# A change to a kernel

A Trainium2 kernel in raw Bass. Each change is traced through the code before it is run; then its result is given, and at the end why.

## The inputs

From the reference program:

~~~python
D_MODEL = 1024
BATCH = 1
SEQ = 512
DEPTH = 1
HEAD_DIM = 64
A_HEADS = 8
DIL_PATTERNS = ((128, 1), (512, 4), (2048, 16))
DIL_BLOCK = 128
B_HEADS = 8
B_KV_HEADS = 2
B_GROUP = B_HEADS // B_KV_HEADS
CMP_LEN = 32
CMP_STRIDE = 16
CMP_HIDDEN = 128
SEL_BLOCK = 64
SEL_TOPN = 16
SEL_Q_CHUNK = 64
CMP_OVERLAP = (1.0, 2.0, 2.0, 2.0, 1.0)
WIN_LEN = 512
WIN_BLOCK = 128
N_BRANCH = 3
REL_BUCKETS = 32
REL_MAX_DIST = 2048
N_HEADS_TOTAL = A_HEADS + B_HEADS
FFN_HIDDEN = ((-(-8 * D_MODEL // 3)) + 255) // 256 * 256
RMS_EPS = 1e-6
A_WIDTH = A_HEADS * HEAD_DIM
B_WIDTH = B_HEADS * HEAD_DIM
KV_WIDTH = B_KV_HEADS * HEAD_DIM
GATE_WIDTH = B_HEADS * N_BRANCH
IN_SPLITS = (A_WIDTH, A_WIDTH, A_WIDTH, B_WIDTH, KV_WIDTH, KV_WIDTH, KV_WIDTH, KV_WIDTH, KV_WIDTH, KV_WIDTH, GATE_WIDTH)
IN_WIDTH = sum(IN_SPLITS)
SCALE = HEAD_DIM ** -0.5
DEPTH_2 = 2
GRID_W = 64
CTX_LEN = 256
AXIS_DIM = HEAD_DIM // 2
ROPE_THETA = 10000.0
EPS = 1e-6
Q_BLOCK = 128
N_MOD = 6
GLA_HEADS = 4
def setup_inputs(seed=0):
    out = dict(first_inputs(seed))
    for name, value in second_inputs(seed + 1).items():
        if name != "x":
            out[name + "_2"] = value
    return out
def setup_inputs(seed=0):
    import zlib
    import numpy as np
    out = dict(_drawn_inputs(seed))
    spreads = {}
    factors = {'norm1_g': 4.904,
     'rel_bias': 3.523,
     'cmp_k_b1': 8.0,
     'cmp_v_b1': 5.941,
     'norm2_g': 3.127,
     'norm_mix_2': 5.705,
     'norm_ffn_2': 3.452,
     'gla_gate_b_2': 4.685,
     'gla_out_norm_2': 8.0,
     'att_q_norm_2': 8.0,
     'att_k_norm_2': 8.0,
     'swa_sink_2': 8.0,
     'swa_q_norm_2': 8.0,
     'swa_k_norm_2': 8.0,
     'router_group_b_2': 7.654,
     'router_expert_b_2': 7.583}
    for name, (base, spread) in spreads.items():
        noise = np.random.default_rng([zlib.crc32(name.encode()), seed]).standard_normal(out[name].shape)
        drawn = base * np.exp(spread * noise) if base else spread * noise
        out[name] = jnp.asarray(drawn.astype(out[name].dtype))
    for name, factor in factors.items():
        out[name] = (out[name] * factor).astype(out[name].dtype)
    return out
~~~

## The kernel

This version passes the check below. Parts that the changes do not touch are left out, as marked.

~~~python
from contextlib import ExitStack
import numpy as np
import concourse.bass as bass
from concourse import mybir
F32 = mybir.dt.float32
U8, U32, I32 = mybir.dt.uint8, mybir.dt.uint32, mybir.dt.int32
ALU = mybir.AluOpType
ACT = mybir.ActivationFunctionType
AXX = mybir.AxisListType.X
P = 128
D = 1024
DK = D // P
SEQ, CTX = 512, 256
ST, CT = SEQ // P, CTX // P
NT = ST + CT
# ... lines 16 to 19 left out
IN_W = 3 * 512 + 512 + 6 * 128 + 24
AQ, AK, AV, BQ = 0, 512, 1024, 1536
KC, VC, KSL, VSL, KW, VW, GL = (2048 + 128 * i for i in range(7))
CMP_LEN, CMP_STRIDE, CMP_HID = 32, 16, 128
NCMP = SEQ // CMP_STRIDE - 1
FFN = 2816
BUCKETS, MAX_DIST = 32, 2048
ROW = 640
# ... lines 28 to 33 left out
NEXP, NGRP, EXH = 16, 4, 256
# ... lines 35 to 38 left out
def _t5_bucket(dist):
    half = BUCKETS // 2
# ... lines 41 to 83 left out
class Tally:
    def __init__(self, sem):
        self.sem, self.total = sem, 0
    def reserve(self, n):
        base = self.total
        self.total += n
        return base
class Chain:
    def __init__(self, eng, sem):
        self.eng, self.sem, self.n = eng, sem, 0
# ... lines 94 to 99 left out
class Banks:
    def __init__(self, k, owners, first=0, count=8, lane=0):
        self.k, self.owners, self.first, self.count = k, owners, first, count
        self.full_sem, self.taken_sems = k.lanes[lane]
        self.full = self.full_sem.reserve(len(owners))
        self.base = {e: self.taken_sems[e].reserve(sum(o == e for o in owners)) for e in ("act", "dve")}
    def bank(self, u):
        return self.k.ps[:, self.first + u % self.count, :]
    def may_fill(self, pe, u):
        if u >= self.count:
            self.taken(pe, u - self.count)
    def taken(self, eng, v):
        o = self.owners[v]
        eng.wait_ge(self.taken_sems[o].sem, self.base[o] + self.owners[:v + 1].count(o))
    def filled(self, ins):
        ins.then_inc(self.full_sem.sem, 1)
    def await_full(self, eng, u):
        eng.wait_ge(self.full_sem.sem, self.full + u + 1)
    def take(self, u, ins):
        ins.then_inc(self.taken_sems[self.owners[u]].sem, 1)
# ... lines 120 to 122 left out
    def __init__(self, k):
        self.k = k
    def tensor(self, pe):
        pass
    def vector(self, dve, ch):
        pass
    def scalar(self, act, ch):
        pass
# ... lines 131 to 133 left out
    def __init__(self, k, *parts):
        super().__init__(k)
        self.parts = parts
    def tensor(self, pe):
        for s in self.parts:
            s.tensor(pe)
    def vector(self, dve, ch):
        for s in self.parts:
            s.vector(dve, ch)
    def scalar(self, act, ch):
        for s in self.parts:
            s.scalar(act, ch)
# ... lines 146 to 148 left out
def alternate(n):
    return ["act" if i % 2 else "dve" for i in range(n)]
class Ring:
    def __init__(self, k):
        self.k, self.loads, self.next = k, [], 0
        self.landed_at, self.count = [], [0] * SLOTS
# ... lines 155 to 160 left out
    def slot(self, n):
        return self.k.ring[:, n % SLOTS, :]
    def await_landed(self, pe, n):
        pe.wait_ge(self.k.landed[n % SLOTS], self.landed_at[n])
# ... lines 165 to 181 left out
def plan_columns(k, w, k0, kn, c0, cn):
    src = w[k0 * P:(k0 + kn) * P, c0:c0 + cn].rearrange("(c p) n -> p c n", p=P)
    return k.rg.plan([(lambda s: s[:, 0:kn * cn].rearrange("p (c n) -> p c n", c=kn), src)])
class Linear(Stage):
    def __init__(self, k, lhs, nk, w, width, tiles, take, owners=None, rows=P):
        super().__init__(k)
        self.lhs, self.tiles, self.take_fn, self.nk, self.rows = lhs, tiles, take, nk, rows
        self.blocks = []
        for c0 in range(0, width, 512):
            cn = min(512, width - c0)
            slots = [(k0, min(4, nk - k0), plan_columns(k, w, k0, min(4, nk - k0), c0, cn)) for k0 in range(0, nk, 4)]
            self.blocks.append((c0, cn, slots))
        n = len(self.blocks) * len(tiles)
        self.banks = Banks(k, owners or alternate(n))
    def tensor(self, pe):
        k, u0 = self.k, 0
        for c0, cn, slots in self.blocks:
# ... lines 199 to 215 left out
    def _take(self, eng, name, ch):
        u = 0
        for c0, cn, _ in self.blocks:
            for t in self.tiles:
                if self.banks.owners[u] == name:
                    self.banks.await_full(eng, u)
                    self.banks.take(u, self.take_fn(eng, name, ch, t, c0, cn, self.banks.bank(u)[:, 0:cn]))
                u += 1
    def vector(self, dve, ch):
        self._take(dve, "dve", ch)
    def scalar(self, act, ch):
        self._take(act, "act", ch)
def copy(eng, name, out, src, scale=None):
    if name == "act":
        return eng.activation(out, src, ACT.Copy, scale=1.0 if scale is None else scale)
    if scale is None:
        return eng.tensor_copy(out, src)
    return eng.tensor_scalar(out, src, scale, None, ALU.mult)
class Norm(Stage):
    def __init__(self, k, sets, banks=8):
        super().__init__(k)
        self.sets = sets
        self.tiles = [t for ts, _, _ in sets for t in ts]
        self.units = [(i, c) for i in range(len(sets)) for c in range(DK)]
        self.banks = Banks(k, alternate(len(self.units)), 0, banks)
        self.sq = k.norm_squares.reserve(len(self.tiles))
        self.rt = k.norm_roots.reserve(1)
        self.hn = k.norm_rows.reserve(len(self.tiles))
    def scalar(self, act, ch):
        k = self.k
        for i, t in enumerate(self.tiles):
            act.activation(k.HN[:, t, :], k.X[:, t, :], ACT.Square,
                           accum_out=k.ss[:, t:t + 1]).then_inc(k.norm_squares.sem, 1)
        act.wait_ge(k.norm_mean.sem, self.mean + 1)
        t0, t1 = self.tiles[0], self.tiles[-1] + 1
        act.activation(k.ss2[:, t0:t1], k.ss2[:, t0:t1], ACT.Sqrt).then_inc(k.norm_roots.sem, 1)
        self._take(act, "act")
# ... lines 253 to 273 left out
    def _take(self, eng, name):
# ... lines 275 to 289 left out
def norm_stage(k, sets, banks=8):
# ... lines 291 to 293 left out
class Transposes(Stage):
    def __init__(self, k, units):
        super().__init__(k)
        self.units = units
        self.banks = Banks(k, alternate(len(units)))
    def tensor(self, pe):
        for u, (src, rows, tiles, dst, scale) in enumerate(self.units):
            self.banks.may_fill(pe, u)
            for j, t in enumerate(tiles):
                last = pe.transpose(self.banks.bank(u)[0:rows, j * P:(j + 1) * P], src(t), self.k.ident[:, :])
            self.banks.filled(last)
    def _take(self, eng, name):
        for u, (src, rows, tiles, dst, scale) in enumerate(self.units):
            if self.banks.owners[u] == name:
                self.banks.await_full(eng, u)
                self.banks.take(u, copy(eng, name, dst, self.banks.bank(u)[0:rows, 0:len(tiles) * P], scale))
    def vector(self, dve, ch):
        self._take(dve, "dve")
    def scalar(self, act, ch):
        self._take(act, "act")
class PairAttention(Stage):
    def __init__(self, k, packs, width, off_p, off_t, sbufs, tbanks, loads=None, side=None):
# ... lines 316 to 319 left out
        self.units = [(pi, ui, u) for pi, pk in enumerate(packs) for ui, u in enumerate(pk["units"])]
# ... lines 321 to 323 left out
        owners, self.chunks, self.rb = [], [[] for _ in self.units], {}
# ... lines 325 to 348 left out
        self.add = k.packs_added.reserve(sum(not pk["first"] for pk in packs))
# ... lines 350 to 383 left out
    def tensor(self, pe):
        k, N = self.k, len(self.units)
        for i in range(N + 3):
            if i < N:
# ... lines 388 to 395 left out
                else:
                    n, at = u["n"], 0
                    half = n // 2 if n > 512 else 512
                    for kT, kn in u["keys"]:
                        done = 0
# ... lines 401 to 447 left out
                    for a in range(self.packs[pi]["tiles"]):
# ... lines 449 to 472 left out
                    m = 2 * self.packs[pi]["tiles"]
# ... lines 474 to 483 left out
                act.activation(self.raw(pi), self.split(pi, self.O(self.packs[pi]["tiles"] * P)),
                               ACT.Copy).then_inc(k.out_taken.sem, 1)
        if self.side:
            self.side.scalar_end(act)
    def _copies(self, eng, name, j):
        if not 0 <= j < len(self.units):
            return
        rows = NCMP if self.units[j][2]["cmp"] else P
        for c, h, b0, bn in self.chunks[j]:
            if self.t.owners[c] == name:
                self.t.await_full(eng, c)
# ... lines 495 to 498 left out
    def vector(self, dve, ch):
# ... lines 500 to 503 left out
        for i in range(N + 4):
            if i < N:
# ... lines 506 to 511 left out
                if i >= 2:
                    dve.wait_ge(k.psum_full.sem, self.t.full + self.chunks[i - 2][-1][0] + 1)
# ... lines 514 to 525 left out
                else:
                    for h in range(2):
                        c = 2 * ui + h
                        bias = u["bias"](h) if u["bias"] is not None else k.zeros[:, 0:n]
                        sink = self.packs[pi]["sink"]
# ... lines 531 to 535 left out
                    m = self.packs[pi]["tiles"]
# ... lines 537 to 541 left out
                if u.get("frees"):
                    dve.wait_ge(k.scores_topped.sem, self.s_top + 2 * i + 2)
                    dve.drain().then_inc(k.bias_used.sem, 1)
# ... lines 545 to 547 left out
            if pi is not None:
                pk = self.packs[pi]
                r = self.rb[pi]
                self.t.await_full(dve, r)
                dve.wait_ge(k.out_taken.sem, self.o_out + pi + 1)
                raw = self.raw(pi)
                self.t.take(r, dve.tensor_tensor(raw, self.split(pi, self.t.bank(r)[:, 0:pk["tiles"] * P]), raw, ALU.mult))
                self.t.taken(dve, r)
                dve.drain().then_inc(k.packs_scaled.sem, 1)
            pi = self.ended(i - 1)
            if pi is not None:
                pk = self.packs[pi]
                m = 2 * pk["tiles"]
# ... lines 561 to 571 left out
                if pk["gate"] is not None:
# ... lines 573 to 575 left out
                    ins = dve.tensor_tensor(rd3, rd3, pk["gate"], ALU.mult)
                ins.then_inc(k.recips_done.sem, 1)
            self._copies(dve, "dve", i - 1)
    def gpsimd(self, pool, ch):
# ... lines 580 to 583 left out
        for q, heads in enumerate(self.loads):
# ... lines 585 to 588 left out
            for h, src in enumerate(heads):
                pool.dma_start(k.bias[:, q % 2, h, :], src).then_inc(k.bias_landed[q % 2].sem, 16)
# ... lines 591 to 599 left out
class Load(Stage):
    def __init__(self, k, pairs):
        super().__init__(k)
        self.pairs = pairs
        self.base = k.small_landed.reserve(16 * len(pairs))
    def gpsimd(self, pool, ch):
        for dst, src in self.pairs:
            pool.dma_start(dst, src).then_inc(self.k.small_landed.sem, 16)
        pool.wait_ge(self.k.small_landed.sem, self.base + 16 * len(self.pairs))
class ModStart(Stage):
    def __init__(self, k):
        super().__init__(k)
        self.clear = k.step_done.reserve(1)
    def vector(self, dve, ch):
        k = self.k
        dve.memset(k.sc[:, :, :], 0.0).then_inc(k.step_done.sem, 1)
        ch.step(dve.memset(k.modb, 0.0))
    def scalar(self, act, ch):
# ... lines 618 to 628 stand in the diff
        self.k, self.dram, self.bank, self.hooks = k, dram, bank, hooks
        n = len(self.ROUNDS)
        self.slots = []
        for i, (l, r) in enumerate(self.ROUNDS):
            for c in range(DK):
                src = A["mod_w_2"][l][c * P:(c + 1) * P, 2048 * r:2048 * (r + 1)]
# ... lines 635 to 642 left out
        self.turned, self.taken = k.mods_turned.reserve(n), k.mods_taken.reserve(n)
# ... lines 644 to 652 left out
    def tensor(self, pe, hook):
# ... lines 654 to 658 left out
        for i, c in self.steps(hook):
            if c < DK:
                n = self.slots[DK * i + c]
                if c == 0 and i:
                    pe.wait_ge(k.mods_taken.sem, self.taken + i)
                k.rg.await_landed(pe, n)
# ... lines 665 to 669 left out
                else:
                    last.then_inc(k.mods_full.sem, 1)
                    pe.drain().then_inc(k.weights_used, 1)
# ... lines 673 to 677 left out
    def vector(self, dve, ch, hook):
# ... lines 679 to 681 left out
        for i, c in self.steps(hook):
# ... lines 683 to 690 left out
            elif c == DK:
                dve.wait_ge(k.mods_turned.sem, self.turned + i + 1)
# ... lines 693 to 695 left out
                if r == 2:
                    dve.wait_ge(k.mods_taken.sem, self.taken + i + 1)
# ... lines 698 to 714 left out
class BiasRows(Stage):
    def __init__(self, k, table, hot, buf):
        super().__init__(k)
        self.table, self.hot, self.buf = table, hot, buf
        self.banks = Banks(k, ["dve"] * 4, 6, 2, lane=1)
        self.units = [(s, c0, min(512, ROW - c0)) for s in range(2) for c0 in (0, 512)]
    def tensor(self, pe):
        for u, (s, c0, cn) in enumerate(self.units):
            self.banks.may_fill(pe, u)
            self.banks.filled(pe.matmul(self.banks.bank(u)[0:8, 0:cn], self.table[:, 8 * s:8 * s + 8],
                                        self.hot[:, s, c0:c0 + cn], start=True, stop=True))
    def vector(self, dve, ch):
        for u, (s, c0, cn) in enumerate(self.units):
            self.banks.await_full(dve, u)
            self.banks.take(u, dve.tensor_copy(self.buf[:, s, c0:c0 + cn], self.banks.bank(u)[0:8, 0:cn]))
class BiasSpread(Stage):
    def __init__(self, k, buf, dram, spread):
        super().__init__(k)
        self.buf, self.dram, self.spread = buf, dram, spread
        self.stored = k.small_landed.reserve(16)
    def gpsimd(self, pool, ch):
        pool.dma_start(self.dram.rearrange("(a h) n -> h a n", a=2), self.buf).then_inc(self.k.small_landed.sem, 16)
        pool.wait_ge(self.k.small_landed.sem, self.stored + 16)
        rows = bass.AP(tensor=self.dram.tensor, offset=self.dram.offset, ap=[[ROW, 16], [0, P], [1, ROW]])
        pool.dma_start(self.spread, rows).then_inc(self.k.bias_spread, 16)
class Compress(Stage):
# ... lines 741 to 743 left out
        self.slots = []
# ... lines 745 to 754 left out
        self.hid = k.cmphid
    def tensor(self, pe):
        k = self.k
        for i in range(2):
            pe.wait_ge(k.step_done.sem, self.blk_ready + i + 1)
            for half in range(2):
                n = self.slots[2 * i + half]
                k.rg.await_landed(pe, n)
                w = k.rg.slot(n).rearrange("p (l h) -> p l h", l=16)
# ... lines 764 to 770 stand in the diff
        pe.wait_ge(k.gates_done.sem, self.hid_done + 2)
        for g in range(2):
            last = pe.matmul(k.ps[64 * g:64 * g + 64, 4, 0:NCMP], k.w2[:, 0, :], self.hid[:, 0, g * NCMP:(g + 1) * NCMP],
                             start=True, stop=True)
        last.then_inc(k.psum_full.sem, 1)
        for g in range(2):
# ... lines 777 to 783 stand in the diff
            pos = k.posT[:, :].unsqueeze(1)
# ... lines 785 to 790 stand in the diff
        dve.tensor_copy(k.vcmp[0:NCMP, :], k.ps[0:NCMP, 5, 0:2 * HD])
    def scalar(self, act, ch):
        k = self.k
# ... lines 794 to 815 stand in the diff
        self.zw, self.parts, self.tmp, self.rope = zw, parts, tmp, rope
        self.asked = k.norm_mean.reserve(len(parts))
        self.got = k.norm_roots.reserve(len(parts))
    def scalar(self, act, ch):
        k = self.k
        for i in range(len(self.parts)):
            act.wait_ge(k.norm_mean.sem, self.asked + i + 1)
            self.scalar_part(act, i)
# ... lines 824 to 827 left out
    def vector(self, dve, ch):
        k = self.k
        for i in range(len(self.parts)):
            self.vector_part(dve, ch, i)
# ... lines 832 to 834 left out
        for tiles, c0, heads, groups in self.parts[i:i + 1]:
# ... lines 836 to 873 left out
class OddIn(Stage):
    def __init__(self, k, lhs, w, gains, tmp, rope):
        super().__init__(k)
        self.lhs = lhs
        allt, seq = list(range(NT)), list(range(ST))
        self.blocks = [(c0, cn, ts, [plan_columns(k, w, k0, 4, c0, cn) for k0 in (0, 4)])
                       for c0, cn, ts in ((OK_, 256, allt), (OQ, 512, seq), (OQ + 512, 512, seq))]
        self.units = [(b, t) for b, x in enumerate(self.blocks) for t in x[2]]
        self.banks = Banks(k, ["act"] * len(self.units))
# ... lines 883 to 885 left out
    def tensor(self, pe):
        k = self.k
        for u, (b, t) in enumerate(self.units):
            c0, cn, ts, slots = self.blocks[b]
            if t == ts[0]:
                for s in slots:
                    k.rg.await_landed(pe, s)
# ... lines 893 to 897 left out
            if t == ts[-1]:
                pe.drain().then_inc(k.weights_used, 2)
    def scalar(self, act, ch):
        k = self.k
        z = k.Zb(OD_W)
        for u, (b, t) in enumerate(self.units):
            c0, cn = self.blocks[b][0:2]
            self.banks.await_full(act, u)
# ... lines 906 to 913 left out
    def vector(self, dve, ch):
        for i in range(len(self.heads.parts)):
            self.banks.taken(dve, NT - 1 + i)
            self.heads.vector_part(dve, ch, i)
class RowNorm(Stage):
    def __init__(self, k, tiles, gain):
        super().__init__(k)
        self.tiles, self.gain = tiles, gain
        self.sq = k.norm_squares.reserve(len(tiles))
        self.mean = k.norm_mean.reserve(1)
        self.rt = k.norm_roots.reserve(1)
    def scalar(self, act, ch):
        k = self.k
        for t in self.tiles:
            act.activation(k.HN[:, t, :], k.X[:, t, :], ACT.Square,
                           accum_out=k.ss[:, t:t + 1]).then_inc(k.norm_squares.sem, 1)
        act.wait_ge(k.norm_mean.sem, self.mean + 1)
        n = len(self.tiles)
        act.activation(k.ss2[:, 0:n], k.ss2[:, 0:n], ACT.Sqrt).then_inc(k.norm_roots.sem, 1)
# ... lines 933 to 942 left out
class EvenIn(Stage):
# ... lines 944 to 947 left out
        self.heads, self.pairs = heads, pairs
# ... lines 949 to 952 left out
        self.blocks = [(c0, cn, [plan_columns(k, w, k0, 4, c0, cn) for k0 in (0, 4)])
                       for c0, cn in ((EQ, 512), (EK, 256), (GV, 512), (GR, 512))]
# ... lines 955 to 964 left out
        self.at = {x: n for n, x in enumerate(keys)}
# ... lines 966 to 971 left out
    def half(self, x, h, side):
# ... lines 973 to 975 left out
    def tensor(self, pe):
# ... lines 977 to 983 left out
        pe.drain().then_inc(k.weights_used, 2)
# ... lines 985 to 1030 left out
    def units(self, pe, n):
        k = self.k
        for x in range(self.unit, self.unit + n):
            b, t = x // NT, x % NT
            c0, cn, slots = self.blocks[b]
# ... lines 1036 to 1098 left out
        before = [self.ORDER[d].index(t) for d in range(2)]
# ... lines 1100 to 1120 left out
        for i, (src, dst, ts, scale) in enumerate(self.pairs):
# ... lines 1122 to 1126 left out
    def head_copies(self, act, which):
        for i in which:
            src, dst, ts, scale = self.pairs[i]
# ... lines 1130 to 1142 left out
        ch.step(act.activation(k.gE, k.gE, ACT.Exp, scale=-1.0))
        ch.wait()
        act.activation(k.gE, k.gE, ACT.Ln, bias=1.0).then_inc(k.gla_logs.sem, 1)
# ... lines 1146 to 1156 left out
        act.activation(k.gKD, k.gKD, ACT.Exp, scale=1.0 / 16.0).then_inc(k.gla_exp.sem, 1)
        act.activation(k.gQD, k.gb, ACT.Exp, scale=1.0 / 16.0).then_inc(k.gla_exp.sem, 1)
# ... lines 1159 to 1188 left out
        act.activation(x, x, ACT.Exp, scale=1.0 / 16.0).then_inc(k.gla_exp.sem, 1)
    def copies(self, act, n):
        z = self.k.Zb(EV_W)
        for x in range(self.copied, self.copied + n):
            b, t = x // NT, x % NT
            c0, cn, _ = self.blocks[b]
# ... lines 1195 to 1263 left out
    def score_copies(self, dve, lv):
        k = self.k
        for v in range(NT):
# ... lines 1267 to 1270 left out
            if lv < 0:
                eye = k.ident[:, :].unsqueeze(1).to_broadcast((P, 4, P))
                ins = dve.scalar_tensor_tensor(acc, ps, 2.0, eye, ALU.mult, ALU.mult)
# ... lines 1274 to 1292 left out
    def state_sums(self, dve, ch, i):
        k = self.k
        for d in range(2):
# ... lines 1296 to 1301 left out
            for p in range(2):
                ins = dve.scalar_tensor_tensor(k.gS[:, d, i, p, :], k.gS[:, d, i - 1, p, :], k.gdecay[:, d, p * NT + t:p * NT + t + 1],
# ... lines 1304 to 1341 left out
    def __init__(self, k, pairs):
        super().__init__(k)
        self.pairs = pairs
        self.base = k.gate_rows.reserve(16 * len(pairs))
    def gpsimd(self, pool, ch):
        for dst, src in self.pairs:
            pool.dma_start(dst, src).then_inc(self.k.gate_rows.sem, 16)
    def vector(self, dve, ch):
        dve.wait_ge(self.k.gate_rows.sem, self.base + 16 * len(self.pairs))
# ... lines 1351 to 1353 left out
        self.l, self.tiles, self.rows_out = l, tiles, rows
        self.banks = Banks(k, ["dve"] * len(tiles), 0, 6)
        self.rows = Banks(k, ["act"] * (2 * len(tiles)), 6, 2, lane=1)
# ... lines 1357 to 1365 left out
        for dst, src in loads:
# ... lines 1367 to 1459 left out
    def __init__(self, k, n):
        super().__init__(k)
        self.n, self.m = n, pairs_bound(n * P)
        self.banks = Banks(k, ["dve"] * 3)
        self.hot = k.step_done.reserve(2)
        self.ready = k.lists_ready.reserve(1)
# ... lines 1466 to 1488 left out
        either, rank, before, tmp = (x[:, 0:n, :] for x in (mo.either, mo.rank, mo.prior, mo.tmp))
        at, at_pair, at_row = (x[:, 0:2 * n] for x in (mo.at, mo.at_pair, mo.at_row))
# ... lines 1491 to 1540 left out
    def __init__(self, k, l, A, router, dispatch, gu_full, y_full):
        self.k, self.w, self.gu_full, self.y_full = k, A["experts"][l], gu_full, y_full
        self.n0 = k.rg.lend(self)
        self.freed, self.lists = router.freed, dispatch.ready
        uses = [len(range(a, NEXP, PLACES)) for a in range(PLACES)]
        self.gu_landed = [t.reserve(32 * n) for t, n in zip(k.gu_landed, uses)]
        self.down_landed = [t.reserve(16 * n) for t, n in zip(k.down_landed, uses)]
        self.ready = k.experts_ready.reserve(2 * NEXP)
# ... lines 1549 to 1580 left out
    def columns(self, e, j, c0, n=512):
        return self.k.places[:, bass.ds(e % PLACES, 1), j, c0:c0 + n].rearrange("p o n -> p (o n)")
class Experts(Stage):
    def __init__(self, k, l, A, router, dispatch, rows, y):
        super().__init__(k)
        self.m, self.rows, self.y, self.router = dispatch.m, rows, y, router
# ... lines 1587 to 1608 left out
    def tensor(self, pe):
        k, w, m = self.k, self.w, self.m
        ps, mo = k.ps, k.mo
# ... lines 1612 to 1635 left out
        before = None
# ... lines 1637 to 1661 left out
        pe.drain().then_inc(k.weights_used, SLOTS)
# ... lines 1663 to 1665 left out
    def scalar(self, act, ch):
        k, mo, ps = self.k, self.k.mo, self.k.ps
# ... lines 1668 to 1692 left out
        def step(b, p, final):
# ... lines 1694 to 1700 left out
            act.activation(mo.silu[:, p, :], ps[:, p, 0:EXH], ACT.Silu).then_inc(self.silu_ready[0], 1)
# ... lines 1702 to 1707 left out
            act.activation(mo.hidT[:, p].rearrange("p c n -> p (c n)"), ps[:, 4 + 3 * p, 0:EXH], ACT.Copy).then_inc(self.hid_out[0], 1)
# ... lines 1709 to 1721 left out
    def vector(self, dve, ch):
        k, mo, ps = self.k, self.k.mo, self.k.ps
# ... lines 1724 to 1746 left out
        def step(b, p, final):
# ... lines 1748 to 1754 left out
            dve.tensor_tensor(mo.hid[:, p, :], ps[:, p, EXH:2 * EXH], mo.silu[:, p, :], ALU.mult).then_inc(self.hid_ready[0], 1)
# ... lines 1756 to 1772 left out
class Combine(Stage):
    def __init__(self, k, tiles, y, out=None):
        super().__init__(k)
        self.tiles, self.y, self.out = tiles, y, out
        n = len(tiles)
        self.stored = k.out_stored.reserve(16 * n if out is not None else 0)
        self.landed = [k.x_landed[p].reserve(32 * ((n + 1 - p) // 2)) for p in range(2)]
        self.half = k.half_done.reserve(n)
        self.done = k.both_done.reserve(n)
    def gpsimd(self, pool, ch):
        k, mo = self.k, self.k.mo
        for i, t in enumerate(self.tiles):
            if i >= 2:
                pool.wait_ge(k.both_done.sem, self.done + i - 1)
# ... lines 1787 to 1792 left out
    def scalar(self, act, ch):
        k, mo = self.k, self.k.mo
        for i, t in enumerate(self.tiles):
            self.rows_landed(act, i)
            if i >= 2:
                act.wait_ge(k.both_done.sem, self.done + i - 1)
            act.activation(mo.sum[:, i % 2, :], mo.yg[:, i % 2, 0, :], ACT.Identity,
                           scale=mo.weight[:, 0, i:i + 1]).then_inc(k.half_done.sem, 1)
# ... lines 1801 to 1805 left out
    def store(self, act, i):
        act.wait_ge(self.k.both_done.sem, self.done + i + 1)
        t = self.tiles[i]
        act.dma_start(self.out[t * P:(t + 1) * P, :], self.k.X[:, t, :]).then_inc(self.k.out_stored.sem, 16)
    def vector(self, dve, ch):
        k, mo = self.k, self.k.mo
        for i, t in enumerate(self.tiles):
            self.rows_landed(dve, i)
            dve.wait_ge(k.half_done.sem, self.half + i + 1)
            g = k.gatebc[:, 0 if t < ST else 1, :]
            acc = mo.sum[:, i % 2, :]
            ch.step(dve.scalar_tensor_tensor(acc, mo.yg[:, i % 2, 1, :], mo.weight[:, 1, i:i + 1], acc, ALU.mult, ALU.add))
            ch.wait()
# ... lines 1819 to 1828 stand in the diff
            for k0 in (0, 4):
                parts = [((lambda s, i=i: s.rearrange("p (c a n) -> p c a n", c=4, a=2)[:, :, i, :]),
# ... lines 1831 to 1870 stand in the diff
        k = K()
        def sb(name, shape, dt=F32):
            return ctx.enter_context(nc.sbuf_tensor(name, shape, dt))
        def sem(name):
            return ctx.enter_context(nc.semaphore(name))
        def tally(name):
            return Tally(sem(name))
        wide = sb("wide", [P, SLOTS * SLOT + DK * NT * P])
        k.ring = wide[:, 0:SLOTS * SLOT].rearrange("p (s n) -> p s n", s=SLOTS)
        k.HT = wide[:, SLOTS * SLOT:SLOTS * SLOT + DK * NT * P].rearrange("p (c n) -> p c n", c=DK)
        k.places = wide[:, 0:PLACES * 3 * SLOT].rearrange("p (a j n) -> p a j n", a=PLACES, j=3)
        k.X = sb("X", [P, NT, D])
        k.Z = sb("Z", [P, NT * EV_W])
        k.T = sb("T", [P, 22 * 512])
        k.ps = ctx.enter_context(nc.psum_tensor("ps", [P, 8, 512], F32))
        k.ident = sb("ident", [P, P])
        k.cmpmask = sb("cmpmask", [P, ST, NCMP])
        k.cmpvalid = sb("cmpvalid", [P, ST])
# ... lines 1889 to 1917 left out
        def Zb(w):
            n = min(NT, NT * EV_W // w)
            return k.Z[:, 0:n * w].rearrange("p (t w) -> p t w", w=w)
        k.Zb = Zb
        T = k.T
        k.HN = T[:, 0:NT * D].rearrange("p (t n) -> p t n", n=D)
        qkT = T[:, 0:14 * SEQ].rearrange("p (b n) -> p b n", n=SEQ)
        k.bias = k.Z[:, 4 * IN_W:4 * IN_W + 2048].rearrange("p (b h n) -> p b h n", b=2, h=2)
# ... lines 1926 to 1933 stand in the diff
        def g4(x):
            return x.rearrange("p (d a n) -> p d a n", d=2, a=2)
        xflat = k.X[:, :, :].rearrange("p t n -> p (t n)")
# ... lines 1937 to 1943 left out
        k.gQD, k.gKD = k.gLR
        k.gkh = T[:, 3072:6144].rearrange("p (d t a n) -> p d t a n", d=2, t=NT, a=2)
        k.gS = T[:, 0:2560].rearrange("p (d i a n) -> p d i a n", d=2, i=5, a=2)
# ... lines 1947 to 1958 stand in the diff
        mo = k.mo = K()
        at = [0]
        def zb(size, pattern=None, **dims):
            x = k.Z[:, at[0]:at[0] + size]
# ... lines 1963 to 1986 left out
        k.weights_used = sem("weights_used")
# ... lines 1988 to 2003 left out
        k.down_landed = [tally(f"down_landed_{i}") for i in range(PLACES)]
        k.gu_copied, k.down_copied = ({n: tally(f"{w}_copied_by_{n}") for n in ("scalar", "vector")} for w in ("gate_up", "down"))
        k.places_free, k.experts_ready = tally("places_free"), tally("experts_ready")
        k.moe_sems = {n: tally("moe_" + n) for n in ("x_transposed", "x_out_act", "x_out_dve", "gu_full", "silu_ready", "hid_ready",
                                                     "hid_transposed", "hid_out", "y_full", "y_out_act", "y_out_dve")}
        k.x_landed = [tally(f"rows_landed_{p}") for p in range(2)]
# ... lines 2010 to 2016 stand in the diff
        k.lanes = [(tally(f"psum_full_{i}"), {"act": tally(f"psum_taken_by_scalar_{i}"), "dve": tally(f"psum_taken_by_vector_{i}")})
                   for i in range(3)]
        k.psum_full = k.lanes[0][0]
        dve_order, act_order, pool_order = sem("vector_order"), sem("scalar_order"), sem("gpsimd_order")
        k.rg = Ring(k)
# ... lines 2022 to 2029 left out
        pairs = [(k.cmpmask[:, :, :], C["cmpmask"]), (k.cmpvalid[:, :], C["cmpvalid"]),
# ... lines 2031 to 2033 left out
                 (k.ggain[:, :], bc(A["gla_out_norm_2"], GDV)), (k.sink[:, :], bc(A["swa_sink_2"], SWA_HEADS)),
                 (k.w2[:, 0, :], A["cmp_k_w2"][0]), (k.w2[:, 1, :], A["cmp_v_w2"][0]), *[(k.gw[32 * j:32 * j + 32, :, :], A["gw"]) for j in range(4)]]
        for i, n in enumerate(("att_q_norm_2", "att_k_norm_2", "swa_q_norm_2", "swa_k_norm_2")):
            pairs.append((k.hgain[:, i, :], bc(A[n], HD)))
        for l in range(2):
            pairs += [(k.rw[:, l, :, 0:4], A["router_group_w_2"][l].rearrange("(c p) n -> p c n", p=P)),
# ... lines 2040 to 2046 stand in the diff
        def gain(i):
            return lambda c: k.gains[:, i, c:c + 1]
        def hT(c, t):
            return k.HT[:, c, t * P:(t + 1) * P]
        def to_z(w, off=0):
            z = k.Zb(w)
            return lambda eng, name, ch, t, c0, cn, ps: copy(eng, name, z[:, t, off + c0:off + c0 + cn], ps)
        def cols(z, c, n=P):
            return lambda t: z[:, t, c:c + n]
        def head_pair(z, c0, r):
# ... lines 2057 to 2072 stand in the diff
        def causal(q, kk, vcol, q0):
            return [dict(cmp=False, n=(i + 1) * P, q=lambda h, i=i: qkT[64 * h:64 * h + 64, q, i * P:(i + 1) * P],
                         keys=[(lambda h: qkT[64 * h:64 * h + 64, kk, :], (i + 1) * P)],
                         bias=lambda h, i=i: k.bias[:, q0 % 2, h, 384 - i * P:512],
# ... lines 2077 to 2084 left out
        for rr in range(4):
            gates = [k.gate3[:, :, 3 * rr + b:3 * rr + b + 13:12] for b in range(3)]
            base = dict(tiles=ST, out=k.HT[:, 4 + rr, 0:SEQ], sink=None, load=len(loads))
# ... lines 2088 to 2097 left out
        def mixT_units(w, starts, tiles):
            zz = k.Zb(w)
            return [(cols(zz, c0), P, ts, k.HT[:, c, cols_of(ts)], None) for c, c0 in enumerate(starts)
                    for ts in ([t for t in tiles if t < ST], [t for t in tiles if t >= ST]) if ts]
        def residual(eng, name, ch, t, c0, cn, ps):
            x = k.X[:, t, c0:c0 + cn]
            return eng.tensor_tensor(x, ps, x, ALU.add)
# ... lines 2105 to 2113 stand in the diff
        def mod_sets(l, w, both):
            m = (0, 3)[w]
            def col(buf, r, at):
                return lambda c: buf[:, at + c, r:r + 1]
# ... lines 2118 to 2121 left out
        def gated_take(gates):
            def fn(eng, name, ch, t, c0, cn, ps):
# ... lines 2124 to 2129 left out
                return eng.drain()
# ... lines 2131 to 2150 left out
        pairs = []
# ... lines 2152 to 2180 left out
        for rr in range(8):
# ... lines 2182 to 2191 left out
            packs.append(dict(units=us, tiles=ST, first=True, out=k.HT[:, rr, 0:SEQ], gate=None,
                              sink=lambda h, rr=rr: k.sink[:, 8 * h + rr:8 * h + rr + 1], sinks=k.sink[:, rr:rr + 9:8]))
# ... lines 2194 to 2196 left out
        def meet(eng, i):
            eng.drain().then_inc(k.stage_done, 1)
# ... lines 2199 to 2201 left out
        def _(sp):
            k.rg.fill(sp)
        @block.tensor
        def _(pe):
# ... lines 2206 to 2209 left out
        def _(dve):
# ... lines 2211 to 2215 left out
        def _(act):
# ... lines 2217 to 2221 left out
        def _(pool):
# ... lines 2223 to 2264 left out
def build(nc, inputs):
    arrays, A, C = {}, {}, {}
    for dst, src, tag in ((A, lay_out(inputs), "in"), (C, shape_constants(), "const")):
        for n, v in src.items():
            arrays[f"{tag}_{n}"] = v
            dst[n] = nc.dram_tensor(f"{tag}_{n}", v.shape, mybir.dt.from_np(v.dtype), kind="ExternalInput").ap()
    out = nc.dram_tensor("out_x", (1, SEQ, D), F32, kind="ExternalOutput").ap()
    scratch = {"bias": nc.dram_tensor("bias_rows", (16, ROW), F32, kind="Internal").ap(),
               "spread": nc.dram_tensor("bias_spread", (16, P, ROW), F32, kind="Internal").ap(),
               "h": [nc.dram_tensor(f"moe_rows_{l}", (n * P, D), F32, kind="Internal").ap() for l, n in enumerate((NT, ST))],
               "y": [nc.dram_tensor(f"moe_out_{l}", (pairs_bound(n * P), P, D), F32, kind="Internal").ap()
                     for l, n in enumerate((NT, ST))],
               "away": nc.dram_tensor("rows_away", (NT * P, D), F32, kind="Internal").ap(),
               "mods": nc.dram_tensor("mod_rows", (2, 2, 6144), F32, kind="Internal").ap()}
    stages = two_blocks(nc, A, C, out, scratch)
    return arrays, stages
def kernel(**inputs):
# ... lines 2282 to 2284 left out
    arrays, _ = build(nc, inputs)
    r = run_bass_kernel_spmd(nc, [arrays], core_ids=[0])
    return r.results[0]["out_x"]
~~~

## The check

Each version is built for the chip and then run in the instruction-level simulator with its race detector on. The run must end, and the outputs must be finite and agree with the reference within bounds. A version can fail by a data race, a semaphore race, a deadlock, NaN or inf, wrong values, a read of memory that it has not written, or a refusal by the build. The simulator fills memory that was never written with NaN and refuses most reads of bytes that still belong to an earlier tile.

## Change 1, to the kernel above

~~~diff
--- before.py
+++ after.py
@@ -618,11 +618,6 @@
         k = self.k
         act.wait_ge(k.step_done.sem, self.clear + 1)
         act.activation(k.sc[:, :, 0:2], k.cc[:, :, :], ACT.Silu).then_inc(k.mods_ready, 1)
-class Masks(Stage):
-    def vector(self, dve, ch):
-        k = self.k
-        dve.tensor_scalar(k.sink[:, :], k.sink[:, :], -1.0, None, ALU.mult)
-        dve.tensor_copy(k.glamask[:, :, :], k.maskf)
 class ModSteps:
     ROUNDS = [(l, r) for l in range(2) for r in range(3)]
     def __init__(self, k, A, dram, bank, hooks):
@@ -764,7 +759,7 @@
                 for l in range(16):
                     for g in range(2):
                         ll = 16 * half + l
-                        last = pe.matmul(k.ps[:, 2 * i + g, 0:NCMP], w[64 * g:64 * g + 64, l, :],
+                        last = pe.matmul(k.ps[:, 4 + 2 * i + g, 0:NCMP], w[64 * g:64 * g + 64, l, :],
                                          self.blk[i][64 * g:64 * g + 64, :, ll], start=(ll == 0), stop=(ll == 31))
                 k.rg.released(last)
             pe.drain().then_inc(k.psum_full.sem, 1)
@@ -777,7 +772,7 @@
             last = pe.matmul(k.ps[0:NCMP, 5, g * HD:(g + 1) * HD], self.hid[:, 1, g * NCMP:(g + 1) * NCMP], k.w2[:, 1, :],
                              start=True, stop=True)
         last.then_inc(k.psum_full.sem, 1)
-    def vector(self, dve, ch):
+    def blocks(self, dve):
         k = self.k
         for i in range(2):
             c16 = self.raw[i].rearrange("p (c l) -> p c l", l=CMP_STRIDE)
@@ -785,6 +780,8 @@
             dve.tensor_tensor(self.blk[i][:, :, 0:16], c16[:, 0:NCMP, :], pos[:, :, 0:16].to_broadcast((P, NCMP, 16)), ALU.add)
             dve.tensor_tensor(self.blk[i][:, :, 16:32], c16[:, 1:NCMP + 1, :], pos[:, :, 16:32].to_broadcast((P, NCMP, 16)), ALU.add)
             dve.drain().then_inc(k.step_done.sem, 1)
+    def taken(self, dve):
+        k = self.k
         dve.wait_ge(k.psum_full.sem, self.kc_full + 1)
         dve.tensor_copy(k.kcmp[:, :], k.ps[:, 4, 0:NCMP])
         dve.wait_ge(k.psum_full.sem, self.kc_full + 2)
@@ -794,22 +791,79 @@
         for i in range(2):
             act.wait_ge(k.psum_full.sem, self.hid_full + i + 1)
             for g in range(2):
-                act.activation(self.hid[:, i, g * NCMP:(g + 1) * NCMP], k.ps[:, 2 * i + g, 0:NCMP],
+                act.activation(self.hid[:, i, g * NCMP:(g + 1) * NCMP], k.ps[:, 4 + 2 * i + g, 0:NCMP],
                                ACT.Gelu_apprx_tanh, bias=k.b1[:, i:i + 1])
             act.drain().then_inc(k.gates_done.sem, 1)
-class Sigmoids(Stage):
-    def __init__(self, k):
+class InProjection(Stage):
+    READY, INSIDE = 2, 3
+    def __init__(self, k, w, blocks, load, compress):
         super().__init__(k)
-        self.done = k.step_done.reserve(1)
+        self.slots, self.units, self.load = [], [], load
+        for b, items in enumerate(blocks):
+            c0, cn = items[0][1], sum(x[2] for x in items)
+            self.slots.append((cn, [plan_columns(k, w, k0, 4, c0, cn) for k0 in (0, 4)]))
+            for kind, at, n, dst, scale in items:
+                self.units += [(b, kind, at - c0, n, t, dst, scale) for t in (range(ST) if kind == "rows" else [0])]
+            if b == self.INSIDE:
+                self.compress = compress()
+        owners = ["act" if dst is None else x for x, (*_, dst, _) in zip(alternate(len(self.units)), self.units)]
+        self.banks = Banks(k, owners, 0, 4, lane=1)
+        self.gated = k.step_done.reserve(1)
+    def last_of(self, b):
+        return max(u for u, x in enumerate(self.units) if x[0] == b)
+    def tensor(self, pe):
+        k = self.k
+        for u, (b, kind, at, n, t, _, _) in enumerate(self.units):
+            cn, slots = self.slots[b]
+            if u == 0 or self.units[u - 1][0] != b:
+                for s in slots:
+                    k.rg.await_landed(pe, s)
+            self.banks.may_fill(pe, u)
+            for c in range(DK):
+                w = k.rg.slot(slots[c // 4])[:, 0:4 * cn].rearrange("p (c n) -> p c n", c=4)[:, c % 4, at:at + n]
+                if kind == "turned":
+                    last = pe.matmul(self.banks.bank(u), w, k.HT[:, c, 0:SEQ], start=(c == 0), stop=(c == DK - 1))
+                else:
+                    last = pe.matmul(self.banks.bank(u)[:, 0:n], k.HT[:, c, t * P:(t + 1) * P], w,
+                                     start=(c == 0), stop=(c == DK - 1))
+            self.banks.filled(last)
+            if u == self.last_of(b):
+                pe.drain().then_inc(k.weights_used, 2)
+                if b == self.INSIDE:
+                    self.compress.tensor(pe)
+    def _take(self, eng, name, u):
+        z = self.k.Zb(IN_W)
+        b, kind, at, n, t, dst, scale = self.units[u]
+        if self.banks.owners[u] != name:
+            return
+        self.banks.await_full(eng, u)
+        if kind == "turned":
+            self.banks.take(u, copy(eng, name, dst, self.banks.bank(u), scale))
+        else:
+            self.banks.take(u, copy(eng, name, z[:, t, scale:scale + n], self.banks.bank(u)[:, 0:n]))
     def scalar(self, act, ch):
         k = self.k
+        for u, x in enumerate(self.units):
+            self._take(act, "act", u)
+            if u == self.last_of(self.INSIDE):
+                self.compress.scalar(act, ch)
         act.activation(k.gate3[:, :, :], k.Zb(IN_W)[:, :, GL:GL + 24], ACT.Sigmoid).then_inc(k.step_done.sem, 1)
     def vector(self, dve, ch):
         k = self.k
-        dve.wait_ge(k.step_done.sem, self.done + 1)
+        for u, x in enumerate(self.units):
+            self._take(dve, "dve", u)
+            if u == self.last_of(self.READY):
+                dve.wait_ge(k.small_landed.sem, self.load.base + 16 * len(self.load.pairs))
+                self.banks.taken(dve, 0)
+                self.banks.taken(dve, 1)
+                self.compress.blocks(dve)
+            if u == self.last_of(self.INSIDE):
+                self.compress.taken(dve)
+        dve.tensor_scalar(k.sink[:, :], k.sink[:, :], -1.0, None, ALU.mult)
+        dve.tensor_copy(k.glamask[:, :, :], k.maskf)
+        dve.wait_ge(k.step_done.sem, self.gated + 1)
         g = k.gate3[:, :, :].rearrange("p t (h b) -> p t h b", b=3)[:, :, :, 0]
-        v = k.cmpvalid[:, :].unsqueeze(2).to_broadcast((P, ST, 8))
-        dve.tensor_tensor(g, g, v, ALU.mult)
+        dve.tensor_tensor(g, g, k.cmpvalid[:, :].unsqueeze(2).to_broadcast((P, ST, 8)), ALU.mult)
 class HeadNorm(Stage):
     def __init__(self, k, zw, parts, tmp, rope):
         super().__init__(k)
@@ -1819,10 +1873,10 @@
             ch.step(dve.tensor_tensor(acc, acc, g, ALU.mult))
             ch.wait()
             dve.tensor_tensor(k.X[:, t, :], k.X[:, t, :], acc, ALU.add).then_inc(k.both_done.sem, 1)
-class Gated(Stage):
-    def __init__(self, k, blocks, tiles):
+class GatedTurned(Stage):
+    def __init__(self, k, blocks, rhs, n, out):
         super().__init__(k)
-        self.tiles = tiles
+        self.rhs, self.n, self.out = rhs, n, out
         self.slots = []
         for pair in blocks:
             s = []
@@ -1831,40 +1885,36 @@
                           w[k0 * P:(k0 + 4) * P, :].rearrange("(c p) n -> p c n", p=P)) for i, w in enumerate(pair)]
                 s.append(k.rg.plan(parts))
             self.slots.append(s)
-        n = self.n = len(blocks) * len(tiles)
-        self.gu = Banks(k, ["dve"] * n)
-        self.silu = k.silu_done.reserve(n)
+        self.chunks = 2 * len(blocks)
+        self.gu = Banks(k, ["act", "dve"] * self.chunks)
     def tensor(self, pe):
-        k, T = self.k, len(self.tiles)
-        for i in range(self.n):
-            j, t = i // T, self.tiles[i % T]
-            s = self.slots[j]
-            if i % T == 0:
+        k = self.k
+        for u in range(2 * self.chunks):
+            s, half, which = self.slots[u // 4], u // 2 % 2, u % 2
+            if u % 4 == 0:
                 k.rg.await_landed(pe, s[0])
                 k.rg.await_landed(pe, s[1])
-            self.gu.may_fill(pe, i)
+            self.gu.may_fill(pe, u)
             for c in range(DK):
-                w = k.rg.slot(s[c // 4]).rearrange("p (c n) -> p c n", c=4)
-                last = pe.matmul(self.gu.bank(i), k.HT[:, c, t * P:(t + 1) * P], w[:, c % 4, :],
-                                 start=(c == 0), stop=(c == DK - 1))
+                w = k.rg.slot(s[c // 4]).rearrange("p (c a n) -> p c a n", c=4, a=2)[:, c % 4, which, half * P:(half + 1) * P]
+                last = pe.matmul(self.gu.bank(u)[:, 0:self.n], w, self.rhs(c), start=(c == 0), stop=(c == DK - 1))
             self.gu.filled(last)
-            if i % T == T - 1:
+            if u % 4 == 3:
                 pe.drain().then_inc(k.weights_used, 2)
     def scalar(self, act, ch):
         k = self.k
-        for i in range(self.n):
-            self.gu.await_full(act, i)
+        for i in range(self.chunks):
+            self.gu.await_full(act, 2 * i)
             if i >= 2:
-                self.gu.taken(act, i - 2)
-            act.activation(k.silub[:, i % 2, :], self.gu.bank(i)[:, 0:EXH], ACT.Silu).then_inc(k.silu_done.sem, 1)
+                self.gu.taken(act, 2 * i - 3)
+            self.gu.take(2 * i, act.activation(k.silub[:, i % 2, 0:self.n], self.gu.bank(2 * i)[:, 0:self.n], ACT.Silu))
     def vector(self, dve, ch):
-        k, T = self.k, len(self.tiles)
-        for i in range(self.n):
-            j, t = i // T, self.tiles[i % T]
-            self.gu.await_full(dve, i)
-            dve.wait_ge(k.silu_done.sem, self.silu + i + 1)
-            self.gu.take(i, dve.tensor_tensor(k.Zb(FFN)[:, t, j * EXH:(j + 1) * EXH], self.gu.bank(i)[:, EXH:2 * EXH],
-                                              k.silub[:, i % 2, :], ALU.mult))
+        k = self.k
+        for i in range(self.chunks):
+            self.gu.await_full(dve, 2 * i + 1)
+            self.gu.taken(dve, 2 * i)
+            self.gu.take(2 * i + 1, dve.tensor_tensor(self.out(i), self.gu.bank(2 * i + 1)[:, 0:self.n],
+                                                      k.silub[:, i % 2, 0:self.n], ALU.mult))
 def two_blocks(nc, A, C, out, scratch):
     ctx = ExitStack()
     with ctx:
@@ -1926,8 +1976,8 @@
         k.zeros = T[:, 9984:10752]
         k.tmp = T[:, 0:2304]
         band = T[:, 10240:11136]
-        k.cmpblk = lambda i: T[:, 8192 + i * 992:8192 + (i + 1) * 992].rearrange("p (n l) -> p n l", l=32)
-        k.cmphid = T[:, 10176:10300].rearrange("p (a n) -> p a n", a=2)
+        k.cmpblk = lambda i: Zb(IN_W)[:, i, 0:992].rearrange("p (n l) -> p n l", l=32)
+        k.cmphid = Zb(IN_W)[:, 3, 0:124].rearrange("p (a n) -> p a n", a=2)
         rawT = T[:, 7168:8192].rearrange("p (a n) -> p a n", a=2)
         def g3(x):
             return x.rearrange("p (a n) -> p a n", a=2)
@@ -1947,12 +1997,12 @@
         k.gO = xflat[:, 3072:6144].rearrange("p (t n) -> p t n", t=NT)
         k.gjunk = T[:, 9216:9728].rearrange("p (h n) -> p h n", h=GH)
         evenrope = T[:, 10752:11264].rearrange("p (t a n) -> p t a n", t=ST, a=2)
-        k.silub = T[:, 6144:6656].rearrange("p (a n) -> p a n", a=2)
+        k.silub = k.Z[:, 0:1024].rearrange("p (a n) -> p a n", a=2)
         k.gatebc = T[:, 8192:10240].rearrange("p (a n) -> p a n", a=2)
         k.gtmp = T[:, 0:512]
         hidT = T[:, :].rearrange("p (c n) -> p c n", n=SEQ)
         rowgain = k.Z[:, 4 * FFN:4 * FFN + D]
-        k.maskf = T[:, 9472:10368].rearrange("p (l n) -> p l n", l=7)
+        k.maskf = Zb(IN_W)[:, 2, 0:896].rearrange("p (l n) -> p l n", l=7)
         k.modb = k.HT[:, 4:6, SEQ:NT * P]
         k.sc = k.HT[:, 6, SEQ:NT * P].rearrange("p (c n) -> p c n", n=32)
         k.modrow = k.Z[:, 4 * IN_W + 2048:4 * IN_W + 2560]
@@ -2010,7 +2060,6 @@
         k.y_stored = [tally(f"y_stored_{p}") for p in range(2)]
         k.out_stored = tally("out_stored")
         k.half_done, k.both_done = tally("half_done"), tally("both_done")
-        k.silu_done = tally("silu_done")
         k.mods_ready = sem("mods_ready")
         k.mods_full, k.mods_added, k.mods_turned, k.mods_taken, k.mods_stored = (
             tally("mods_" + n) for n in ("full", "added", "turned", "taken", "stored"))
@@ -2040,7 +2089,7 @@
                       (k.rw[:, l, :, 4:20], A["router_expert_w_2"][l].rearrange("(c p) n -> p c n", p=P)),
                       (k.rb[:, l, 0:4], bc(A["router_group_b_2"], 4, 4 * l)),
                       (k.rb[:, l, 4:20], bc(A["router_expert_b_2"], 16, 16 * l))]
-        bias_rows = T[0:8, 7440:7440 + 2 * ROW].rearrange("p (a n) -> p a n", a=2)
+        bias_rows = T[0:8, 8192:8192 + 2 * ROW].rearrange("p (a n) -> p a n", a=2)
         seq, allt, ctxt = list(range(ST)), list(range(NT)), list(range(ST, NT))
         def cols_of(ts):
             return slice(ts[0] * P, (ts[-1] + 1) * P)
@@ -2057,16 +2106,20 @@
             return cols(z, c0 + r * P)
         scale = HD ** -0.5
         add(Together(k, norm_stage(k, [(seq, gain(0), None)], 6), BiasRows(k, table, hot, bias_rows)))
-        add(Together(k, ModStart(k), BiasSpread(k, bias_rows, scratch["bias"], scratch["spread"]), Load(k, pairs),
-                     Linear(k, hT, DK, A["w_in"][0], IN_W, seq, to_z(IN_W))))
         z = k.Zb(IN_W)
-        units = [(cols(z, AQ + b * P), P, seq, qkT[:, b, :], scale) for b in range(4)]
-        units += [(cols(z, AK + b * P), P, seq, qkT[:, 4 + b, :], None) for b in range(4)]
-        units += [(head_pair(z, BQ, r), P, seq, qkT[:, 8 + r, :], scale) for r in range(4)]
-        units += [(cols(z, KSL), P, seq, qkT[:, 12, :], None), (cols(z, KW), P, seq, qkT[:, 13, :], None),
-                  (cols(z, KC), P, seq, rawT[:, 0, :], None), (cols(z, VC), P, seq, rawT[:, 1, :], None)]
-        add(Together(k, Masks(k), Transposes(k, units)))
-        add(Together(k, Compress(k, A, rawT[:, 0, :], rawT[:, 1, :]), Sigmoids(k)))
+        def turned(at, dst, scale=None):
+            return ("turned", at, P, dst, scale)
+        def rows(at, n, mine=False):
+            return ("rows", at, n, None if mine else z, at)
+        blocks = [[turned(KC, rawT[:, 0, :]), turned(VC, rawT[:, 1, :]), turned(KSL, qkT[:, 12, :]), rows(VSL, P)],
+                  [turned(KW, qkT[:, 13, :]), rows(VW, P + 24, True)],
+                  [turned(AQ + b * P, qkT[:, b, :], scale) for b in range(4)],
+                  [turned(AK + b * P, qkT[:, 4 + b, :]) for b in range(4)],
+                  [rows(AV, 512)],
+                  [turned(BQ + b * P, qkT[:, 8 + b, :], scale) for b in range(4)]]
+        start, spread, small = ModStart(k), BiasSpread(k, bias_rows, scratch["bias"], scratch["spread"]), Load(k, pairs)
+        add(Together(k, start, spread, small,
+                     InProjection(k, A["w_in"][0], blocks, small, lambda: Compress(k, A, rawT[:, 0, :], rawT[:, 1, :]))))
         def bias_of(h):
             return bass.AP(tensor=scratch["spread"].tensor, offset=scratch["spread"].offset + h * P * ROW + 127,
                            ap=[[ROW - 1, P], [1, 512]])
@@ -2105,9 +2158,8 @@
         add(Linear(k, hT, DK, A["w_out"][0], D, seq, residual, ["dve"] * 8))
         add(norm_stage(k, [(seq, gain(1), None)]))
         wg, wu = A["w_gate"][0], A["w_up"][0]
-        add(Gated(k, [(wg[:, j * EXH:(j + 1) * EXH], wu[:, j * EXH:(j + 1) * EXH]) for j in range(FFN // EXH)], seq))
-        zf = k.Zb(FFN)
-        add(Transposes(k, [(cols(zf, c * P), P, seq, hidT[:, c, :], None) for c in range(FFN // P)]))
+        add(GatedTurned(k, [(wg[:, j * EXH:(j + 1) * EXH], wu[:, j * EXH:(j + 1) * EXH]) for j in range(FFN // EXH)],
+                        lambda c: k.HT[:, c, 0:SEQ], SEQ, lambda i: hidT[:, i, :]))
         add(Together(k, Load(k, [(rowgain, bc(A["norm_f_g"], D))]),
                      Linear(k, lambda c, t: hidT[:, c, t * P:(t + 1) * P], FFN // P, A["w_down"][0], D, seq, residual, ["dve"] * 8)))
         add(RowNorm(k, seq, rowgain))
~~~

### Trace

1. Hunks, in order.
- `Masks` removed; its two DVE lines move to the end of `InProjection.vector`.
- `Compress.tensor` and `.scalar`: hidden banks become `4 + 2 * i + g`, that is 4 to 7. Its `vector` is split into `blocks` and `taken`.
- `Sigmoids` becomes `InProjection`: lane 1, banks 0 to 3, outputs to `qkT`, `rawT` and z; it drives Compress.
- `Gated` becomes `GatedTurned`: 44 units on lane 0, eight banks.
- `cmpblk`, `cmphid`, `maskf` move from T into z; `silub` moves to `Z[0:1024]`; `silu_done` goes; `bias_rows` moves to T 8192:9472.
- Stage lists: projection, transposes and compression become one stage; the FFN transposes go.

2. Columns. With KC=2048 the seven names are 2048, 2176, 2304, 2432, 2560, 2688, 2816. Block 0 is KC, VC, KSL, VSL: `cn`=512. Block 1 is KW plus 152 columns: 280, ending at 2840 = `IN_W`. Blocks 2, 3, 4, 5 are 512 wide at 0, 512, 1024, 1536. A slot read `[:, 0:4 * cn]` split `(c n)` matches `plan_columns`, which fills `s[:, 0:kn * cn]` with `kn`=4. Each `at - c0` picks the right columns.

3. Units: block 0 is u=0..6 (KC, VC, KSL, four VSL), block 1 is 7..11, block 2 is 12..15, block 3 is 16..19, block 4 is 20..23, block 5 is 24..27. Owners alternate, dve first, except 8..11, which are all act because `rows(VW, P + 24, True)` gives `dst` None.

4. Do the new z buffers meet z rows? Rows land only at 1024:1536, 2432:2560 and 2688:2840. `cmpblk` takes tiles 0 and 1, columns 0:992; `maskf` tile 2, 0:896; `cmphid` tile 3, 0:124. All lie below 1024, where the Q and K columns no longer get written. No overlap.

5. Does `bias_rows` collide? The in-projection writes `qkT` at T 0:7168 and `rawT` at 7168:8192 while `BiasSpread` may still read `bias_rows`. Its range 8192:9472 starts exactly after `rawT`. The old range 7440:8720 would have collided; the move closes that. In the preceding stage `HN` covers T 0:6144, also clear. Where `table` and `hot` lie is left out.

6. Bank reuse. PE at u=4 waits on the taking of u=0, at u=27 on u=23, through `may_fill`, using per-owner counts from `self.base[o]`. `BiasRows` also used lane 1, but it was constructed earlier, so its counts precede these bases. Compress counts on `k.psum_full`, which is lane 0; InProjection's fills count on lane 1. The two streams cannot satisfy each other's waits.

7. `rawT` into `blocks`: u=0 is written by DVE, u=1 by ACT. Program order on one engine is not data visibility on DVE; here `self.banks.taken(dve, 0)` and `taken(dve, 1)` wait on both completions. `posT`, `maskf` and `sink` come by DMA: `dve.wait_ge(k.small_landed.sem, self.load.base + 16 * len(self.load.pairs))` is met only by the full count, since `BiasSpread` reserved its 16 first and Pool waits for that store before loading. Whether `posT` is in `pairs` is in a left-out line; `w2` visibly is, and `maskf` must be for the same Load to fill it.

8. PE in Compress: it waits `blk_ready + i + 1`. Reservations on `step_done` are ModStart 1, Compress 2 (built inside the block loop), `gated` 1. Increments occur in that order: DVE memset, two DVE drains, then the ACT sigmoid, which follows `compress.scalar` and hence both drains. No later increment can pass for an earlier one.

9. Deadlock? DVE calls `blocks` after u=15; PE needs up to that taking to fill 19, then waits for the blocks. ACT takes 17 and 19, then waits for `hid_full`, which PE raises once blocks arrive. PE waits `hid_done + 2`, which ACT raises. DVE takes 16 and 18, then waits `kc_full`, which PE raises. PE continues to u=20. Each of these waits is met by something that does not stand behind it. Ring order is also blocks 0 to 3, compression, blocks 4, 5, matching PE's use.

10. PSUM during compression: hidden groups accumulate in banks 4 and 5, then 6 and 7, one group per bank with `start=(ll == 0)`. The two row tiles write different banks, as needed because the Trainium skill's PSUM page forbids concurrent row tiles in one bank. ACT reads 4 and 5 while PE writes 6 and 7. The reuse of 4 and 5 for the outputs follows `gates_done ... hid_done + 2`, which is after ACT's drains. The two V products in bank 5 are single-matmul groups on disjoint columns, so clearing bits loses nothing.

11. Removed stage barriers: is the sigmoid's read of GL ordered after ACT's own copies at 8..11? ACT's last wait is for u=27. PE's fill of 27 came after waits covering every taking through 23, so those copies have completed. `b1` and `w2` are reached through DVE's load wait, then PE, then ACT. Then DVE waits `gated + 1` before multiplying `g`.

12. `GatedTurned`: u=0..43, slot pair `u // 4`, half `u // 2 % 2`, gate or up `u % 2`. Slot view `c=4, a=2`, n=256 matches the plan. Chunk 2j+half gives columns 256j+128half, so `hidT[:, i, :]` is row block i for i=0..21; 22·512 fills T exactly.

13. `silub` reuse: i=2 on ACT waits taken(1), DVE's use of chunk 0; i=21 waits taken(39), chunk 19. DVE chunk i waits taken(2i), the finished Silu. This replaces `silu_done`. PSUM: u=8 waits for u=0. The multiply has one PSUM input and one SBUF input, legal on VectorE. `silub` at `Z[0:1024]` is clear of `HT`, the source, and of `hidT`, the destination. `rowgain` starts at 11264.

14. Removed writers: z's Q, K, KC, VC, KSL, KW and BQ columns are no longer written, nor `Zb(FFN)`. The printed users of those were the transposes, now gone. Attention's value reads are left out; V columns are still written. `qkT` indices 0..3, 4..7, 8..11, 12 and 13 and the scale on queries are all reproduced.

15. No fault was found. The riskiest new access is the compression inside the projection, especially DVE reading `rawT` written by ACT, closed by `self.banks.taken(dve, 1)`, along with the z overlays closed by the unused columns below 1024. What remains is the left-out attention and buffer lines. A pass is expected.

Verdict before the run: it passes the check (chance of passing: 86 in 100).

### Result

The version passed the check. It also gave the right result on a Trainium2 chip.

## Why change 1 passed

A near version deadlocked:

~~~text
DeadlockException: Deadlock detected!
simulate(): machine quiescent with 7 timeline(s) still parked — deadlock:
  Core 0: PL waits for an instruction of its own.
  Core 0: PL is stuck at I-19776 (DMACopy, kernel.py:734): small_landed (Sem110) is 112 and must be >= 544. PL I-19777 (DMACopy, kernel.py:607) would add 16, but comes 1 instruction after this wait, on the same engine; 44 more instructions would add to it.
  Core 0: PE is stuck at I-1154 (EventSemaphore, just before kernel.py:762): step_done (Sem109) is 1 and must be >= 2. DVE I-12048 (Drain, just before kernel.py:780) would add 1, but comes 3 instructions after I-12045, where DVE is stuck; 14 more instructions would add to it.
[cut]
~~~

From that version to this one:

~~~diff
--- before.py
+++ after.py
@@ -2118,6 +2118,6 @@
                   [rows(AV, 512)],
                   [turned(BQ + b * P, qkT[:, 8 + b, :], scale) for b in range(4)]]
-        small = Load(k, pairs)
-        add(Together(k, ModStart(k), BiasSpread(k, bias_rows, scratch["bias"], scratch["spread"]), small,
+        start, spread, small = ModStart(k), BiasSpread(k, bias_rows, scratch["bias"], scratch["spread"]), Load(k, pairs)
+        add(Together(k, start, spread, small,
                      InProjection(k, A["w_in"][0], blocks, small, lambda: Compress(k, A, rawT[:, 0, :], rawT[:, 1, :]))))
         def bias_of(h):
~~~

The place most likely to break is the shared count on `small_landed`. `BiasSpread` and `Load` each fix a base on it by `reserve` in the constructor, while Pool issues their DMAs in the order of `Together`'s parts. The rule comes from the code: reservations on one tally must be made in the order in which the increments are issued.

The passing line `start, spread, small = ModStart(k), BiasSpread(...), Load(k, pairs)` keeps those orders equal. The spread's store is then counted ahead of these loads, and `self.stored + 16` asks for no load that comes later.

The near version built `small = Load(k, pairs)` before `BiasSpread`, so the spread's threshold included the loads' increments. The message shows it: Pool is stuck with `small_landed` at 112, needing 544. The gap of 432 is 27 increments of 16, and the next one comes from I-19777, "1 instruction after this wait, on the same engine". DVE likely parks on its own `small_landed` wait before `blocks` (its line is cut from the message). PE therefore stands at `step_done` 1, needing 2.

The near version's result on a chip is not run. The passing version gave the right result on one.

The trace in hindsight. The forecast was right. Step 7 decided it: "`BiasSpread` reserved its 16 first and Pool waits for that store before loading" holds the order that the near version broke: there the loads reserved first, while Pool still waited for the store before loading. Step 9, on deadlock, follows PE, ACT and DVE but leaves out Pool, and step 15 ranks `rawT` as the riskiest access rather than this order. Steps 7, 8 and 11 lean on left-out lines: `posT` and `b1` in `pairs`, and Compress's reservations on `step_done`. Step 14 leaves the attention's value reads open. The pass shows the left-out lines agree for this input.

To carry over. When a change builds a stage object earlier so that another stage can refer to it, compare the order of `reserve` calls on each shared semaphore with the order in which the engine issues the increments and waits.
